# A change to a kernel

A Trainium2 kernel in raw Bass. Each change is traced through the code before it is run; then its result is given, and at the end why.

## The inputs

From the reference program:

~~~python
D_MODEL = 1024
BATCH = 1
SEQ = 256
DEPTH = 2
CHUNK = 64
Q_BLOCK = 128
RMS_EPS = 1e-6
LN_EPS = 1e-5
ROPE_THETA = 500000.0
ROPE_FRACTION = 4
DIFF_HEADS = D_MODEL // 256
DIFF_HEAD_DIM = 64
DIFF_WIDTH = DIFF_HEADS * 2 * DIFF_HEAD_DIM
CONV_CHANNELS = D_MODEL - DIFF_WIDTH
CONV_WIDTH = 31
SSM_CHANNELS = D_MODEL // 4
SSM_GROUP = 16
SSM_GROUPS = SSM_CHANNELS // SSM_GROUP
SSM_STATE = 64
DT_MIN = 1e-3
DT_MAX = 1e-1
MLA_V_DIM = 128
MLA_HEADS = (D_MODEL - SSM_CHANNELS) // MLA_V_DIM
MLA_NOPE_DIM = 128
MLA_ROPE_DIM = 64
MLA_Q_RANK = D_MODEL // 4
MLA_KV_RANK = D_MODEL // 8
MLA_ROPE_THETA = 10000.0
D_FF = -(-8 * D_MODEL // (3 * 256)) * 256
EVEN_IN = 3 * DIFF_WIDTH + 2 * CONV_CHANNELS
ODD_IN = SSM_CHANNELS + MLA_Q_RANK + MLA_KV_RANK + MLA_ROPE_DIM
GRID_W = 64
CTX_LEN = 256
HEAD_DIM = 64
NA_HEADS = 8
NA_WIN_H = 8
NA_WIN_W = 16
GQA_Q_HEADS = 8
GQA_KV_HEADS = 2
GQA_REP = GQA_Q_HEADS // GQA_KV_HEADS
NA_WIDTH = NA_HEADS * HEAD_DIM
EPS = 1e-6
def setup_inputs(seed=0):
    out = dict(first_inputs(seed))
    for name, value in second_inputs(seed + 1).items():
        if name != "x":
            out[name + "_2"] = value
    return out
def setup_inputs(seed=0):
    import zlib
    import numpy as np
    out = dict(_drawn_inputs(seed))
    spreads = {}
    factors = {'l0_mix_post': 2.814,
     'l0_subln': 3.302,
     'l0_conv_ln_g': 3.852,
     'l0_conv_ln_b': 3.678,
     'l0_ffn_pre': 3.1,
     'l0_ffn_post': 4.4,
     'l1_mix_pre': 4.204,
     'l1_mix_post': 5.059,
     'l1_a_re': 8.0,
     'l1_a_im': 2.829,
     'l1_log_dt': 3.027,
     'l1_b_re': 4.218,
     'l1_b_im': 3.778,
     'l1_c_re': 3.853,
     'l1_c_im': 4.103,
     'l1_b_glu': 8.0,
     'l1_q_norm': 8.0,
     'l1_kv_norm': 5.542,
     'l1_ffn_pre': 4.02,
     'l1_ffn_post': 6.093,
     'b_mod_2': 5.56,
     'norm1_2': 8.0,
     'na_rpb_2': 8.0,
     'q_gain_2': 8.0,
     'k_gain_2': 8.0,
     'norm2_2': 5.361,
     'final_norm_2': 2.82}
    for name, (base, spread) in spreads.items():
        noise = np.random.default_rng([zlib.crc32(name.encode()), seed]).standard_normal(out[name].shape)
        drawn = base * np.exp(spread * noise) if base else spread * noise
        out[name] = __import__('jax').numpy.asarray(drawn.astype(out[name].dtype))
    for name, factor in factors.items():
        out[name] = (out[name] * factor).astype(out[name].dtype)
    return out
~~~

## The kernel

This version passes the check below. Parts that the changes do not touch are left out, as marked.

~~~python
from contextlib import ExitStack
import numpy as np
import concourse.bass as bass
from concourse import mybir
F32 = mybir.dt.float32
F32R = mybir.dt.float32r
I32 = mybir.dt.int32
ALU = mybir.AluOpType
ACT = mybir.ActivationFunctionType
AX_X = mybir.AxisListType.X
P = 128
D = 1024
SEQ = 256
TT = SEQ // P
KD = D // P
FF = -(-8 * D // (3 * 256)) * 256
HALF = 1024
RING = 6
LINE = 24
GU_W = 256
FF_STEPS = FF // GU_W
GU_CH = KD * 2 * GU_W // HALF
DN_CH = GU_W // P
# ... lines 24 to 121 left out
class Plan:
# ... lines 123 to 127 left out
    def gemm(self, name, w, widths, at=None, pair=None, halves=1, modulated=(), k_groups=None):
# ... lines 129 to 134 left out
        tiles, col, rows = [], 0, w.shape[0] // P
# ... lines 136 to 169 left out
    def split(self, end):
        return end - sum(j < end for j in self.whole)
# ... lines 172 to 174 left out
def build(nc, a, out):
    plan = Plan()
# ... lines 177 to 216 left out
    NORMS = ["mix0", "ffn0", "mix1", "ffn1", "mix_c0", "ffn_c0", "mix_x0", "ffn_x0", "mix_c1", "mix_x1", "ffn_x1"]
    norm_no = {n: i for i, n in enumerate(NORMS)}
    RES = ["out0", "ffn0", "out1", "ffn1", "o_c0", "ffn_c0", "o_x0", "ffn_x0", "o_x1", "ffn_x1"]
    res_no = {n: i for i, n in enumerate(RES)}
    GATED = RES[4:]
    gate_no = {n: i for i, n in enumerate(GATED)}
    AHEAD = {"mix_c0": "ffn1", "mix_x0": "ffn_c0", "mix_c1": "ffn_x0"}
    EARLY = [*AHEAD, "mix_x1"]
    UNDIVIDED = {"mix0": None, "ffn0": "out0", "mix1": "ffn0", "ffn1": "out1"}
    SPREAD = ["ffn_c0", "ffn_x0", "ffn_x1"]
# ... lines 227 to 240 left out
    with ExitStack() as stack:
        def sb(name, shape, dt=F32, st=stack):
            return st.enter_context(nc.sbuf_tensor(name, shape, dt))
        def sem(name):
            return stack.enter_context(nc.semaphore(name))
# ... lines 246 to 251 left out
        rdiag = sb("rdiag", [P, TT, P])
        sb("line", [P, LINE])
        raw = sb("raw", [P, RING, HALF])
        wh = sb("wh", [P, RING, HALF], F32R)
        wl = sb("wl", [P, RING, HALF], F32R)
        X = sb("X", [P, TT, D])
        Y = sb("Y", [P, TT, D])
        xh = sb("xh", [P, KD, SEQ], F32R)
        xl = sb("xl", [P, KD, SEQ], F32R)
        xf = sb("xf", [P, 2, 512])
        gain = sb("gain", [P, D])
        hh = sb("hh", [P, DN_CH, SEQ], F32R)
        hl = sb("hl", [P, DN_CH, SEQ], F32R)
# ... lines 265 to 268 left out
        C = extra[:, :].rearrange("p (t d) -> p t d", t=TT)
# ... lines 270 to 343 left out
        early = gates[:, 0, :].rearrange("p (t d) -> p t d", t=TT)
# ... lines 345 to 352 left out
        bank = [stack.enter_context(nc.psum_tensor(f"bank{i}", [P, 512], F32)) for i in range(8)]
# ... lines 354 to 357 left out
        accb = [[bank[0], bank[1]], [bank[2], bank[3]]]
# ... lines 359 to 361 left out
        def V_(name, k=None):
            s, e = VCOL[name]
            return vec[:, s:e] if k is None else vec[:, s + k:s + k + 1]
        def R_(name):
            return row[:, RCOL[name][0]:RCOL[name][1]]
        ident = C_("ident")
# ... lines 368 to 383 left out
        sumsq, std, rstd, sumsq4, spare = scalars(TT), scalars(TT), scalars(TT), scalars(4), scalars(1)
        back, back_q, root_bias = scalars(TT), scalars(TT), scalars(TT)
        nmax, rsum, rinv, rinv2 = scalars(4), scalars(4), scalars(4), scalars(8)
        rsum2 = scalars(8)
        mx0, sm0, rv0 = scalars(16), scalars(16), scalars(16)
        lamp, lam = scalars(2), scalars(1)
        osq, osd, ors = scalars(8), scalars(8), scalars(8)
        lsq, lsd, lrs = scalars(4), scalars(4), scalars(4)
        gsq, gsd, grs = scalars(20), scalars(20), scalars(20)
        nscale, csilu, gcol = scalars(8), scalars(16), scalars(8)
        dt, mag, th, th16, kf, cs, sn, fre, fim, t8a, t8b, den = (scalars(8) for _ in range(12))
        ki = scalars(8).bitcast(I32)
# ... lines 396 to 402 stand in the diff
        raw_loaded = [sem(f"raw_loaded{i}") for i in range(RING)]
        hi_ready, lo_ready, chunk_used = sem("hi_ready"), sem("lo_ready"), sem("chunk_used")
        const_set = sem("const_set")
        norm_ss, norm_std, norm_xn = sem("norm_ss"), sem("norm_std"), sem("norm_xn")
        norm_tr, norm_col, norm_xt, xt_split = sem("norm_tr"), sem("norm_col"), sem("norm_xt"), sem("xt_split")
        evac, o_rows, res_half = sem("evac"), sem("o_rows"), sem("res_half")
        y_half, res_ss, res_std, res_done = (sem(n) for n in ("y_half", "res_ss", "res_std", "res_done"))
        silu_ready, h_ready, hid_tr, hid_split = sem("silu_ready"), sem("h_ready"), sem("hid_tr"), sem("hid_split")
        dve_step, act_step = sem("dve_step"), sem("act_step")
        c_silu, c_set, disc_a, disc_v, b_bar, b_tr, b_ev = (sem(n) for n in ("c_silu", "c_set", "disc_a", "disc_v", "b_bar", "b_tr", "b_ev"))
        lam_p, lam_e = sem("lam_p"), sem("lam_e")
        mod_row, mod_tr, mod_ready = sem("mod_row"), sem("mod_tr"), sem("mod_ready")
        glu_sig, glu_done, rope_done = sem("glu_sig"), sem("glu_done"), sem("rope_done")
        qk_tr, qk_ev, sc_done, max_done, exp_done, w_done = (sem(n) for n in ("qk_tr", "qk_ev", "sc_done", "max_done", "exp_done", "w_done"))
        wt_tr, wt_ev, pv_done, o_sq, o_std, o_norm, o_tr = (sem(n) for n in ("wt_tr", "wt_ev", "pv_done", "o_sq", "o_std", "o_norm", "o_tr"))
        u_tr, u_ev, conv_y, conv_mean, conv_sq, conv_var, conv_std, conv_xc, conv_z = (
            sem(n) for n in ("u_tr", "u_ev", "conv_y", "conv_mean", "conv_sq", "conv_var", "conv_std", "conv_xc", "conv_z"))
        lat_ss, lat_std, lat_xn, lat_tr, lat_ev = (sem(n) for n in ("lat_ss", "lat_std", "lat_xn", "lat_tr", "lat_ev"))
        ssm_ut, ssm_uev, mla_rope, mla_tr, mla_ev = (sem(n) for n in ("ssm_ut", "ssm_uev", "mla_rope", "mla_tr", "mla_ev"))
        c_neg, uq_ev, bu_done, bu_taken, x_state, y_state, y_skip, z_gelu, z_glu, z_sig = (
            sem(n) for n in ("c_neg", "uq_ev", "bu_done", "bu_taken", "x_state", "y_state", "y_skip", "z_gelu", "z_glu", "z_sig"))
        at_sc, at_max, at_exp, at_p, at_rinv, at_tr, at_ev, at_pv, at_y = (
            sem(n) for n in ("at_sc", "at_max", "at_exp", "at_p", "at_rinv", "at_tr", "at_ev", "at_pv", "at_y"))
        scale_set, bias_set, g_sq, g_std, qkv_ready, qt_tr, qt_ev = (
            sem(n) for n in ("scale_set", "bias_set", "g_sq", "g_std", "qkv_ready", "qt_tr", "qt_ev"))
        gate_sig, m_ready, m_tr, m_ev, diag_set, gate_mm, gate_set, fin_ss, fin_std, fin, fin_half, fin_root, fin_gain, fin_act, end_done = (
            sem(n) for n in ("gate_sig", "m_ready", "m_tr", "m_ev", "diag_set", "gate_mm", "gate_set", "fin_ss", "fin_std", "fin", "fin_half", "fin_root", "fin_gain", "fin_act", "end_done"))
# ... lines 430 to 436 left out
        def turn_banks(name):
            if name == "ffn0":
                return bank[2:6]
            if name == "ffn1":
                return [bank[4], bank[5], bank[6], bank[2]]
            if name in AHEAD or name.startswith("ffn"):
                return bank[4:8]
            if name == "mix_x1":
                return [bank[6], bank[7], *pair_of("in_c1", 1)]
            job = name.replace("mix_", "in_").replace("mix", "in").replace("m_", "o_")
            return [b for b in bank[0:6] if b not in pair_of(job, 0)]
# ... lines 448 to 454 stand in the diff
        @block.sync
        def _(sp):
            def load_x(half, loaded):
                for t in range(TT):
                    sp.dma_start(X[:, t, half], a["x"][t * P:t * P + P, half]).then_inc(loaded, 16)
            load_x(slice(0, D // 2), x_in)
            sp.dma_start(con[:, 0:P], a["consts"][:, 0:P]).then_inc(ident_in, 16)
            sp.dma_start(vec[:, :], a["vecs"]).then_inc(vec_in, 16)
            def slot_free(j):
                if j >= RING and j - RING in plan.whole:
                    sp.wait_ge(chunk_used, j - RING + 1)
                elif j >= RING:
                    sp.wait_ge(lo_ready, plan.split(j - RING + 1))
                    if j - RING < FIRST_LOWS:
                        sp.wait_ge(lo_first, j - RING + 1)
            def load(j):
                w, k, rows, col, width = plan.source[j]
                slot_free(j)
                dst = raw[:, j % RING, 0:rows * width].rearrange("p (k n) -> p k n", k=rows)
                src = w[k * P:(k + rows) * P, col:col + width].rearrange("(k p) n -> p k n", p=P)
                if rows > 1:
                    h = rows // 2
                    parts = [(dst[:, 0:h], src[:, 0:h]), (dst[:, h:], src[:, h:])]
                else:
                    h = width // 2
                    parts = [(dst[:, :, 0:h], src[:, :, 0:h]), (dst[:, :, h:], src[:, :, h:])]
# ... lines 481 to 492 left out
            def load_ffn(name, between=None):
                j0 = plan.first[name]
                gate, up, down = plan.source[name]
                for c in range(GU_CH):
# ... lines 497 to 500 left out
                if j0 - 1 in plan.whole:
                    sp.wait_ge(chunk_used, j0)
                with sp.Fori(0, FF_STEPS - 1) as i:
                    for c in range(GU_CH + DN_CH):
                        j = j0 + GU_CH + c
                        sp.wait_ge(lo_ready, i * RING + plan.split(j - RING + 1))
                        if c < GU_CH:
# ... lines 508 to 514 left out
            def load_ctx():
                sp.wait_ge(chunk_used, plan.mod_end[1])
# ... lines 517 to 519 left out
            for name in plan.order:
# ... lines 521 to 526 left out
                else:
                    for j in range(plan.first[name], plan.end(name)):
# ... lines 529 to 531 left out
                        if j == 3:
                            sp.dma_start(con[:, P:], a["consts"][:, P:]).then_inc(con_in, 16)
                            sp.dma_start(row[:, :], a["rows"].broadcast_to([P, NR])).then_inc(row_in, 16)
                            sp.dma_start(gain[:, :], a["post"][0:1, :].broadcast_to([P, D])).then_inc(gain_in, 16)
            sp.wait_ge(xt_split, n_split)
            sp.dma_start(fgain, a["post"][4:5, :].broadcast_to([P, D])).then_inc(fgain_in, 16)
# ... lines 538 to 552 left out
        def _(pool):
            def lo(j, n):
                s = j % RING
                pool.wait_ge(hi_ready, plan.split(j + 1))
                h = n // 2
                if j < FIRST_LOWS:
                    nc.gpsimd.tensor_tensor(wl[:, s, 0:h], raw[:, s, 0:h], words(wh)[:, s, 0:h], ALU.subtract)\
                      .then_inc(lo_ready, 1)
                    return
                nc.gpsimd.tensor_tensor(wl[:, s, 0:h], raw[:, s, 0:h], words(wh)[:, s, 0:h], ALU.subtract)
                nc.gpsimd.tensor_tensor(wl[:, s, h:n], raw[:, s, h:n], words(wh)[:, s, h:n], ALU.subtract)\
                  .then_inc(lo_ready, 1)
            for name in plan.order:
                j0 = plan.first[name]
                if name.startswith("ffn"):
                    for c in range(RING):
                        lo(j0 + c, HALF)
                    with pool.Fori(0, FF_STEPS - 1) as i:
                        for c in range(RING):
                            s = (j0 + c) % RING
                            pool.wait_ge(hi_ready, i * RING + plan.split(j0 + RING + c + 1))
                            nc.gpsimd.tensor_tensor(wl[:, s, :], raw[:, s, :], words(wh)[:, s, :], ALU.subtract)\
                              .then_inc(lo_ready, 1)
# ... lines 576 to 585 left out
        def _(act):
            at = [0]
            def hi_until(end):
                for j in range(at[0], min(end, plan.count)):
# ... lines 590 to 594 left out
                    if j >= RING:
                        act.wait_ge(chunk_used, j - RING + 1)
                    nc.scalar.activation(wh[:, s, 0:n], raw[:, s, 0:n], ACT.Copy).then_inc(hi_ready, 1)
# ... lines 598 to 622 left out
            def gated_roots(name, src):
# ... lines 624 to 634 left out
                for t in range(TT):
                    residual_done("o" + name[3:], t)
                    act.wait_ge(norm_ss, TT * n + t)
                    nc.scalar.activation(flat[:, 512:], src[:, t, 512:], ACT.Square, accum_out=sumsq[:, t:t + 1]).then_inc(norm_ss, 1)
# ... lines 639 to 641 left out
            def norm_turned(name, scale, shift):
                n, banks = norm_no[name], turn_banks(name)
                for pair in range(KD // 2):
                    act.wait_ge(norm_tr, 4 * early_no[name] + pair + 1)
                    for k in (2 * pair, 2 * pair + 1):
                        src = banks[pair][:, 256 * (k % 2):256 * (k % 2) + 256]
                        nc.scalar.activation(src, src, ACT.Identity, scale=scale(k), bias=shift(k)).then_inc(norm_xt, 1)
            def norm_high(name, gains, pairs):
                for pair in pairs:
                    if pair == 3:
                        act.wait_ge(xt_split, split_at[name] + 2)
                    for k in (2 * pair, 2 * pair + 1):
                        act.wait_ge(norm_col, KD * col_no[name] + k + 1)
                        nc.scalar.activation(xh[:, k, :], column(name, k), ACT.Identity, scale=V_(gains, k), bias=zero)\
                          .then_inc(norm_xt, 1)
            def backs_ready(name):
                act.wait_ge(norm_xn, TT * norm_no[name] + TT)
# ... lines 659 to 663 left out
            def post_bias(name):
                act.wait_ge(res_ss, 4 * res_no[name] + TT)
                step(nc.scalar.activation(root_bias, sumsq4[:, 0:TT], ACT.Identity, scale=1.0 / D, bias=eps6))
                settle()
            def post_root(name, t):
                act.wait_ge(res_ss, 4 * res_no[name] + 3 + t)
                nc.scalar.activation(std[:, t:t + 1], sumsq4[:, TT + t:TT + t + 1], ACT.Sqrt, scale=1.0 / D, bias=root_bias[:, t:t + 1])\
                  .then_inc(res_std, 1)
            def load_gain(name, next_gain):
                act.wait_ge(y_half, 4 * res_no[name] + 4)
                act.dma_start(gain[:, :], a["post"][next_gain:next_gain + 1, :].broadcast_to([P, D])).then_inc(gain_in, 16)
            def post_gemm(name):
                banks = [pair_of(name, n) for n in range(2)]
                hi_until(last_of(name, 0) + RING - 2)
                act.wait_ge(chunk_used, last_of(name, 0))
# ... lines 679 to 684 left out
                act.wait_ge(out_rows, ("out0", "out1").index(name) + 1)
                post_square(name, 1, 0, banks[1][0])
                post_root(name, 0)
                act.wait_ge(chunk_used, last_of(name, 1))
                post_square(name, 1, 1, banks[1][1])
                post_root(name, 1)
            def post_ffn(name):
# ... lines 692 to 703 left out
                act.wait_ge(chunk_used, plan.end(name))
                post_square(name, 1, 1, accb[1][1])
                post_root(name, 1)
            def residual_done(name, t):
                act.wait_ge(res_done, TT * res_no[name] + t + 1)
            def ffn(name, sg, pieces=(), ahead=lambda: None):
# ... lines 710 to 714 left out
                def silu(banks):
                    for t in range(TT):
                        nc.scalar.activation(sg[:, t, :], banks[t][:, 0:GU_W], ACT.Silu,
                                             scale=back[:, t:t + 1] if name in UNDIVIDED else 1.0).then_inc(silu_ready, 1)
                act.wait_ge(chunk_used, j0 + GU_CH)
                silu(gub0)
                j1 = j0 + RING + GU_CH
                act.wait_ge(h_ready, TT * (f * FF_STEPS + 1))
                def loop_step(j1, i):
                    def hi_in_loop(j):
                        s = j % RING
                        act.wait_ge(raw_loaded[s], i * 32 + 32 * (j // RING + 1))
                        act.wait_ge(chunk_used, i * RING + (j - RING + 1))
                        nc.scalar.activation(wh[:, s, :], raw[:, s, :], ACT.Copy).then_inc(hi_ready, 1)
                    for c in range(GU_CH):
                        hi_in_loop(j1 + c)
                    act.wait_ge(chunk_used, i * RING + (j1 + GU_CH - RING))
# ... lines 732 to 743 left out
                act.wait_ge(chunk_used, j0 + FF_CH - 2 * DN_CH)
# ... lines 745 to 798 left out
            act.wait_ge(chunk_used, last_of("in0", 4))
# ... lines 800 to 894 left out
            for i in range(3):
                hi_until(plan.tiles["uq"][i][2][0][0] + RING)
                act.wait_ge(chunk_used, plan.tiles["uq"][i][2][-1][0] + 1)
# ... lines 898 to 900 left out
            def evac_mla(b):
                act.wait_ge(mla_tr, b + 1)
                src = bank[b % 4]
# ... lines 904 to 910 left out
                else:
                    nc.scalar.activation(qrT[:, 2, :], src[:, 0:256], ACT.Copy).then_inc(mla_ev, 1)
                    ins = nc.scalar.activation(krT, src[:, 256:512], ACT.Copy)
                ins.then_inc(mla_ev, 1)
            for i in range(3):
                hi_until(plan.tiles["ukv"][i][2][0][0] + RING)
                act.wait_ge(chunk_used, plan.tiles["ukv"][i][2][-1][0] + 1)
# ... lines 918 to 949 left out
            last = [tile[2][-1][0] for tile in plan.tiles["out1"]]
# ... lines 951 to 964 left out
            def mod_norm(name, s, l, shift, meanwhile):
# ... lines 966 to 968 left out
                for k in range(KD):
                    act.wait_ge(norm_mid, KD * g + k + 1)
                    nc.scalar.activation(xh[:, k, :], column(name, k), ACT.Identity, bias=mod_col(l, shift, k, s))\
                      .then_inc(norm_xt, 1)
            def evac_qk(name, s, first=0, last=7):
                for b, (dst, src) in list(enumerate(qk_banks(name, s)))[first:last]:
                    q = qt_at[name] + b
                    act.wait_ge(qt_tr, q + 1)
                    nc.scalar.activation(dst, src[:, :].rearrange("p (a b) -> p a b", a=2), ACT.Copy).then_inc(qt_ev, 1)
# ... lines 978 to 983 left out
            def half_block(s, l, ahead=lambda: None):
                name = f"{'cx'[s]}{l}"
                if name == "x1":
                    act.wait_ge(scale_set, norm_no["mix_x1"] - 3)
# ... lines 988 to 993 left out
                else:
                    act.wait_ge(scale_set, norm_no[f"mix_{name}"] - 3)
# ... lines 996 to 1014 left out
                def exps(u):
# ... lines 1016 to 1019 left out
                    if u >= 8 and u % 4 == 0:
                        act.wait_ge(at_rinv, 2 * MH + 8 * ("c0", "x0", "x1").index(name) + u // 4 - 1)
# ... lines 1022 to 1057 left out
                ffn(f"ffn_{name}", sg2, [lambda h=h: load_bias(("c0", "x0").index(name), slice(h, h + 2)) for h in range(0, NAH, 2)]
# ... lines 1059 to 1072 left out
            def last_scaled(t, n):
# ... lines 1074 to 1076 left out
                nc.scalar.activation(half, half, ACT.Copy, scale=rstd[:, t:t + 1]).then_inc(fin_act, 1)
# ... lines 1078 to 1088 left out
        def _(dve):
# ... lines 1090 to 1094 left out
            def settle(back=0):
                dve.wait_ge(dve_step, steps[0] - back)
            def split(k, n, src, done):
                h = xh[:, k:k + n, :]
                shaped = src.rearrange("p (a b) -> p a b", a=n)
                step(v.tensor_copy(h, shaped))
                settle()
                v.tensor_tensor(xl[:, k:k + n, :], shaped, words(h), ALU.subtract).then_inc(done, 1)
            def norm_rows(name, src):
                n = norm_no[name]
                for t in range(TT):
# ... lines 1106 to 1113 stand in the diff
                dve.wait_ge(scale_set, n - 3)
                for t in range(TT):
                    dve.wait_ge(root_spread, TT * g + t + 1)
                    step(v.tensor_copy(rdiag[:, t, :], spread_bank[t][:, 0:P]))
                settle()
                for pair in range(4):
                    for k in (2 * pair, 2 * pair + 1):
                        dve.wait_ge(norm_col, KD * col_no[name] + k + 1)
                        v.scalar_tensor_tensor(out=column(name, k), in0=column(name, k), scalar=nscale[:, k:k + 1],
                                               in1=rdiag.rearrange("p t c -> p (t c)"), op0=ALU.mult, op1=ALU.mult).then_inc(norm_mid, 1)
                    for k in (2 * pair, 2 * pair + 1):
                        dve.wait_ge(norm_xt, KD * n + k + 1)
                        ins = v.scalar_tensor_tensor(out=xl[:, k, :], in0=column(name, k), scalar=shift(k), in1=words(xh)[:, k, :],
                                                     op0=ALU.add, op1=ALU.subtract)
                        ins.then_inc(xt_split, 1) if k % 2 else step(ins)
            def norm_splits(name):
                n = norm_no[name]
                for pair in range(KD // 2):
                    dve.wait_ge(norm_xt, KD * n + 2 * pair + 2)
                    split(2 * pair, 2, turn_banks(name)[pair][:, :], xt_split)
            def norm_low(name, gains, pairs):
                for pair in pairs:
                    for k in (2 * pair, 2 * pair + 1):
                        dve.wait_ge(norm_xt, KD * norm_no[name] + k + 1)
                        ins = v.scalar_tensor_tensor(out=xl[:, k, :], in0=column(name, k), scalar=V_(gains, k), in1=words(xh)[:, k, :],
                                                     op0=ALU.mult, op1=ALU.subtract)
                        ins.then_inc(xt_split, 1) if k % 2 else step(ins)
            def norm_backs(name):
                n = norm_no[name]
                for t in range(TT):
                    dve.wait_ge(norm_std, TT * n + t + 1)
                    v.reciprocal(back[:, t:t + 1], std[:, t:t + 1]).then_inc(norm_xn, 1)
                dve.wait_ge(norm_xn, TT * n + TT)
            def tile_done(name, i):
                dve.wait_ge(chunk_used, plan.tiles[name][i][2][-1][0] + 1)
# ... lines 1149 to 1154 left out
            def post(name, banks, after_halves=lambda: None):
                m, r = x_half_at[name], 4 * res_no[name]
                def branch(n, t):
                    return banks[n][t][:, :] if n == 0 else Y[:, t, 512:]
                def product(n, t):
                    dve.wait_ge(res_ss, r + 2 * n + t + 1)
                    v.tensor_tensor(branch(n, t), banks[n][t][:, :], gain[:, 512 * n:512 * n + 512], ALU.mult)\
                     .then_inc(y_half, 1)
                def root(t):
                    dve.wait_ge(res_std, r // 2 + t + 1)
                    step(v.reciprocal(rstd[:, t:t + 1], std[:, t:t + 1]))
# ... lines 1166 to 1170 left out
                dve.wait_ge(gain_in, 16 * (res_no[name] + 1))
# ... lines 1172 to 1174 left out
                dve.wait_ge(y_half, r + 2)
# ... lines 1176 to 1180 left out
                dve.wait_ge(y_half, r + 4)
# ... lines 1182 to 1191 left out
            def ffn(name, sg, h, meanwhile=None, ahead=None):
                f = FFNS.index(name)
                def hidden(banks, i=None):
                    at = lambda n: n * (f * FF_STEPS) if i is None else i * n + n * (f * FF_STEPS + 1)
                    for t in range(TT):
# ... lines 1197 to 1200 left out
                        else:
                            v.tensor_tensor(h[:, t, :], sg[:, t, :], banks[t][:, GU_W:], ALU.mult).then_inc(h_ready, 1)
                    dve.wait_ge(hid_tr, at(1) + 1)
                    src = scratch[:, :].rearrange("p (a b) -> p a b", a=DN_CH)
                    v.tensor_copy(hh[:, :, :], src).then_inc(hid_split, 1)
                    dve.wait_ge(hid_split, at(2) + 1)
                    v.tensor_tensor(hl[:, :, :], src, words(hh)[:, :, :], ALU.subtract).then_inc(hid_split, 1)
# ... lines 1208 to 1229 left out
            def low_half(j):
                n = size(j) // 2
                dve.wait_ge(hi_ready, j + 1)
                v.tensor_tensor(wl[:, j, n:2 * n], raw[:, j, n:2 * n], words(wh)[:, j, n:2 * n], ALU.subtract).then_inc(lo_first, 1)
# ... lines 1234 to 1347 left out
            def take_rotated(i, lo, scale):
                tile_done("in0", i)
                banks = pair_of("in0", i)
# ... lines 1351 to 1407 left out
            dve.wait_ge(lo_ready, plan.split(plan.end("in0")))
            conv(14)
            for qb in range(2):
                dve.wait_ge(sc_done, qb + 1)
                n, banks = ((P, (4, 5)), (SEQ, (0, 1, 2, 3)))[qb]
# ... lines 1413 to 1468 left out
            def modulation(l):
# ... lines 1470 to 1473 left out
                for c in range(4):
                    src = modbank[:, 24 * c:24 * c + 24].rearrange("p (n s) -> p n s", s=2)
# ... lines 1476 to 1636 left out
            def head_norm(name, s, l, first):
# ... lines 1638 to 1640 left out
                rows = gst_c1 if name == "c1" else gst
# ... lines 1642 to 1697 left out
            def half_block(s, l, last_addition=lambda: None, ahead=None):
# ... lines 1699 to 1702 left out
                if f"mix_{name}" in AHEAD:
                    last_addition()
                    dve.wait_ge(res_done, TT * (res_no[AHEAD[f"mix_{name}"]] + 1))
# ... lines 1706 to 1709 left out
                rows = gst_c1 if name == "c1" else gst
                norm = head_norm(name, s, l, GQH if name == "c1" else 0)
                for i, what in enumerate(tiles):
# ... lines 1713 to 1728 left out
                    if s == XS and what == 4:
                        dve.wait_ge(bias_in, 16 * NAH // 2 * (l + 1))
                        table = bias.rearrange("p h d u -> p (h d) u")
                        v.tensor_tensor(table, table, spread(C_("colmask").unsqueeze(1), NAH * 6, 64), ALU.add).then_inc(bias_set, 1)
# ... lines 1733 to 1759 left out
                def sums(c):
# ... lines 1761 to 1766 left out
                    v.tensor_copy(rspread[:, c % 2, :].rearrange("p (u d) -> p u d", d=HD),
                                  spread(rinv2[:, at:at + 4].unsqueeze(2), 4, HD)).then_inc(at_rinv, 1)
# ... lines 1769 to 1774 left out
                def y_split(pair):
                    dve.wait_ge(at_y, y_at[name] + 2 * pair + 2)
                    dve.wait_ge(chunk_used, plan.tiles[job][PRELUDE + 3][2][pair][0] + 1)
# ... lines 1778 to 1799 left out
                def gated(branch, i):
                    to, at = ((m2, Y)[branch], D * branch + 512 * i)
# ... lines 1802 to 1809 left out
                def m_split(pair):
                    dve.wait_ge(m_ev, 4 * n + pair + 1)
                    k = slice(2 * pair, 2 * pair + 2)
                    src = turn_banks(f"m_{name}")[pair][:, :].rearrange("p (a b) -> p a b", a=2)
                    v.tensor_tensor(xl[:, k, :], src, words(xh)[:, k, :], ALU.subtract).then_inc(xt_split, 1)
# ... lines 1815 to 1838 left out
            def last_gated(t, n):
                half = slice(512 * n, 512 * n + 512)
                if (t, n) == (1, 1):
                    dve.wait_ge(chunk_used, plan.end("ffn_x1"))
# ... lines 1843 to 1845 left out
            def last_addition(t, n):
                half = slice(512 * n, 512 * n + 512)
                v.tensor_tensor(X[:, t, half], accb[n][t][:, :], X[:, t, half], ALU.add).then_inc(fin_half, 1)
            def last_root(t):
                dve.wait_ge(fin_std, t + 1)
                v.reciprocal(rstd[:, t:t + 1], std[:, t:t + 1]).then_inc(fin_root, 1)
# ... lines 1852 to 1871 left out
        def _(pe):
            mm, tr = nc.tensor.matmul, nc.tensor.transpose
            def chunk_ready(j):
                pe.wait_ge(hi_ready, plan.split(j + 1))
                pe.wait_ge(lo_ready, plan.split(j + 1))
# ... lines 1877 to 1882 left out
            def x_ready(name, pairs=4):
                pe.wait_ge(xt_split, split_at[name] + pairs)
            def tile_chunk(name, i, part, shift=0, rows_done=None):
                width, parts = plan.tiles[name][i][1:]
                j, k0, rows = parts[part]
# ... lines 1888 to 1891 left out
                for r, t in by_row if rows_done else by_weight:
                    k = k0 + r
                    first, last = part == 0 and r == 0, part == len(parts) - 1 and r == rows - 1
# ... lines 1895 to 1899 left out
                ins.then_inc(chunk_used, 1)
# ... lines 1901 to 1910 left out
            def gemm(name, shift=0, x_name=None):
                for i in range(len(plan.tiles[name])):
                    if i == 1 and x_name in AHEAD:
                        pe.wait_ge(res_done, TT * (res_no[AHEAD[x_name]] + 1))
                    column_tile(name, i, shift, x_name if i == 0 else None)
            def mod_chunk(j):
                w, k0, rows, col, width = plan.source[j]
# ... lines 1918 to 1920 left out
                for r in range(rows):
                    for half in range(2):
                        k, strip = k0 + r, 32 * (2 * r + half)
                        ins = mm(modbank[strip:strip + 32, 0:SEQ], cw[:, k, c],
                                 raw[:, j % RING, r * width + SEQ * half:r * width + SEQ * half + SEQ],
                                 start=n == 0 and k < 2, stop=n == 11 and k >= KD - 2, skip_group_check=True)
                ins.then_inc(chunk_used, 1)
            def modulate(name, pieces=slice(None)):
                for j in range(plan.first[name], plan.end(name))[pieces]:
                    mod_chunk(j)
            def mod_turn(l):
                pe.wait_ge(mod_row, l + 1)
                for c in range(4):
                    half, b = divmod(c, 2)
                    ins = mm(modbank[:, 24 * c:24 * c + 24], mod_rows[:, P * b:P * b + P], C_("modsum")[:, 24 * half:24 * half + 24],
                             start=True, stop=True, skip_group_check=True)
                ins.then_inc(mod_tr, 1)
            def turn(b, src, done):
                for i in range(2):
                    for t in range(TT):
                        ins = tr(b[:, 256 * i + P * t:256 * i + P * t + P], src(i, t), ident)
                ins.then_inc(done, 1)
            def rows_turn(name, pairs=range(4)):
                n = norm_no[name]
                rows = early if name in EARLY else C if name == "ffn_c0" else X
                if name in SPREAD:
                    if 0 in pairs:
                        pe.wait_ge(res_half, TT * (gate_no[f"o{name[3:]}"] // 2 + 1))
                    else:
                        pe.wait_ge(res_done, TT * res_no[f"o{name[3:]}"] + TT)
                elif name == "mix0":
                    pe.wait_ge((x_in1, x_in)[0 in pairs], 16 * TT)
                elif name in UNDIVIDED:
                    res = UNDIVIDED[name]
                    if 0 in pairs:
                        pe.wait_ge(x_half, x_half_at[res] + TT)
                    else:
                        pe.wait_ge(res_done, TT * res_no[res] + TT)
                else:
                    pe.wait_ge(norm_xn, TT * n + TT)
                if name not in EARLY:
                    for k in range(2 * pairs[0], 2 * pairs[0] + 4):
                        for t in range(TT):
                            ins = tr(column(name, k)[:, P * t:P * t + P], rows[:, t, k * P:k * P + P], ident)
                        ins.then_inc(norm_col, 1)
                    return
                for pair in pairs:
                    if name == "mix_x1" and pair == 2:
                        pe.wait_ge(evac, plan.tile_no["in_c1"] + 2)
                    turn(turn_banks(name)[pair], lambda i, t: rows[:, t, (2 * pair + i) * P:(2 * pair + i + 1) * P], norm_tr)
            def ffn(name, h, between=lambda: None, ahead=None):
                f, j0 = FFNS.index(name), plan.first[name]
                def gate_up(j, i=None, step=0, x_name=None, chunks=range(GU_CH)):
                    more = 0 if i is None else i * RING
                    banks = gub if step else gub0
                    if step > 1:
                        pe.wait_ge(h_ready, (0 if i is None else i * TT) + TT * (f * FF_STEPS + step))
# ... lines 1978 to 1986 stand in the diff
                            for t in range(TT):
                                x = slice(t * P, t * P + P)
                                ins = product(banks[t][:, :], xh[:, k, x], xl[:, k, x], wh[:, s, w], wl[:, s, w],
                                              k == 0, k == KD - 1)
                        ins.then_inc(chunk_used, 1)
                def hidden_turn(i=None, step=0):
                    pe.wait_ge(h_ready, (0 if i is None else i * TT) + TT * (f * FF_STEPS + step + 1))
                    if f + step:
                        pe.wait_ge(hid_split, (0 if i is None else i * 2) + 2 * (f * FF_STEPS + step))
# ... lines 1996 to 2003 stand in the diff
                        ending = last and c == DN_CH - 1
                        by_row = ending and name == "ffn_x1"
                        for n, t in ((0, 0), (1, 0), (0, 1), (1, 1)) if by_row else ((0, 0), (0, 1), (1, 0), (1, 1)):
                            w, x = slice(n * 512, n * 512 + 512), slice(t * P, t * P + P)
                            ins = product(accb[n][t][:, :], hh[:, c, x], hl[:, c, x], wh[:, s, w], wl[:, s, w],
                                          first and c == 0, ending)
                            if by_row and (n, t) != (1, 1):
                                ins.then_inc(end_done, 1)
                            elif ending and (n, t) != (1, 1):
                                ins.then_inc(acc_done, 1)
                        ins.then_inc(chunk_used, 1)
                gate_up(j0, x_name=name, chunks=range(1))
                if name in UNDIVIDED:
                    x_ready(name, 2)
# ... lines 2018 to 2027 stand in the diff
                    gate_up(j1 + RING, i, 2)
                    down(j1 + RING + GU_CH, i, 1)
                    hidden_turn(i, 2)
                if ahead:
                    rows_turn(ahead, (0, 1))
                down(j0 + FF_CH - DN_CH, step=FF_STEPS - 1, last=True)
            def softmax(name, n_units, scores, p_ring, p_slots, pT, kcs, weighted, per_chunk, fill=lambda u: None):
                u0 = unit_at[name]
                if y_at[name]:
                    pe.wait_ge(at_y, y_at[name])
                def score(u):
# ... lines 2039 to 2049 left out
                for u in range(n_units):
# ... lines 2051 to 2056 left out
                    for kc in range(kcs(u)):
                        ins = tr(bank[3 + u % 2][:, kc * P:kc * P + P], p_ring[:, u % p_slots, kc * P:kc * P + P], ident)
# ... lines 2059 to 2062 left out
            def keep_pace(n):
                for _ in range(n):
                    mm(pair_of("in0", 0)[0][:, 0:P], ones[:, :], ones[:, :], start=True, stop=True, skip_group_check=True)
# ... lines 2066 to 2074 left out
            for i in range(5):
                if i >= 3:
                    pe.wait_ge(evac, plan.tile_no["in0"] + i - 2)
                for part, (j, k0, rows) in enumerate(plan.tiles["in0"][i][2]):
                    if i == 0:
                        x_ready("mix0", (k0 + rows) // 2)
# ... lines 2081 to 2103 left out
            for qb in range(2):
                n, per = ((P, 4), (SEQ, 2))[qb]
                for h in range(DHEADS):
                    for half in range(2):
                        i, c = h + DHEADS * half, slice(64 * half, 64 * half + 64)
                        b = bank[(4 if qb == 0 else 0) + i // per][:, (i % per) * n:(i % per) * n + n]
                        ins = mm(b, qkT[c, h, qb * P:qb * P + P], qkT[c, DHEADS + h, 0:n], start=True, stop=True,
                                 skip_group_check=True)
# ... lines 2112 to 2147 left out
            def normalised(at, src, done):
                for c in range(CONV_T):
                    ins = mm(scratch[:, at:at + SEQ], avg[:, :], src[:, SEQ * c:SEQ * c + SEQ], start=c == 0, stop=c == CONV_T - 1,
                             skip_group_check=True)
# ... lines 2152 to 2176 left out
            def drive(j):
                if j >= 2:
                    pe.wait_ge(bu_taken, j - 1)
                for i in range(2):
                    ins = mm(drive_bank[j % 2][:, SEQ * i:SEQ * i + SEQ], bt[i][:, j, :], uT1[:, j // 4, :], start=True, stop=True,
                             skip_group_check=True)
                ins.then_inc(bu_done, 1)
            def state(j):
                pe.wait_ge(x_state, 3 * j + 3)
                y = state_bank[:, SEQ * (j // 4):SEQ * (j // 4) + SEQ]
                for i in range(2):
                    for n, z in enumerate((z_cos, z_sin)):
                        x = z[:, SEQ * (i if n == 0 else i):SEQ * (i if n == 0 else i) + SEQ]
                        ins = mm(y, cz[i][:, j, :], x, start=j == 0 and i == 0 and n == 0, stop=j % 4 == 3 and i == 1 and n == 1,
                                 skip_group_check=True)
# ... lines 2192 to 2238 left out
            def mla_turn(b):
                if b >= 4:
                    pe.wait_ge(mla_ev, b - 3)
                def src(i, t):
# ... lines 2243 to 2259 left out
            def mla_scores(u):
# ... lines 2261 to 2266 left out
                mm(b[:, 0:n], qrT[r, h // 2, q], krT[r, 0:n], start=False, stop=True, skip_group_check=True).then_inc(at_sc, 1)
            def mla_values(h):
# ... lines 2269 to 2273 left out
                mm(mla_out[:, P:SEQ], v1[:, 1, e], w[:, 1, P:], start=False, stop=True, skip_group_check=True).then_inc(at_pv, 1)
# ... lines 2275 to 2315 left out
            def root_rows(name):
                for t in range(TT):
                    pe.wait_ge(norm_xn, TT * norm_no[name] + t + 1)
                    mm(spread_bank[t][:, 0:P], ones[:, :], rdiag[:, t, :], start=True, stop=True, skip_group_check=True)                      .then_inc(root_spread, 1)
# ... lines 2320 to 2328 left out
            def half_block(s, l, context_turn=None):
# ... lines 2330 to 2332 left out
                def qk_turn(b):
                    what, half = ([("k", 0), ("k", 1), ("gk", 0)] if name == "c1" else
                                  [("q", 0), ("q", 1), ("k", 0), ("k", 1), ("gq", 0), ("gq", 1), ("gk", 0)])[b]
                    if what in ("gq", "gk"):
                        pe.wait_ge(qkv_ready, ("c0", "x0", "c1", "x1").index(name) + 1)
                    else:
                        pe.wait_ge(evac, tile0 + (1 if name == "c1" else 3 if what == "q" else 4))
                    def src(i, t):
# ... lines 2341 to 2345 left out
                if name == "c1":
                    for i in range(3):
                        if i == 1:
                            pe.wait_ge(res_done, TT * (res_no[AHEAD["mix_c1"]] + 1))
# ... lines 2350 to 2356 left out
                for i in range(PRELUDE):
                    if i == 1 and f"mix_{name}" in AHEAD:
                        pe.wait_ge(res_done, TT * (res_no[AHEAD[f"mix_{name}"]] + 1))
# ... lines 2360 to 2373 left out
                def scores(i):
# ... lines 2375 to 2387 left out
                    for n, k in enumerate(sets):
                        for e in range(2):
# ... lines 2390 to 2392 left out
                            ins = mm(unit_bank(2 * i + e)[:, SEQ * n:SEQ * n + SEQ], lhs, rhs, start=n == 0, stop=True,
                                     skip_group_check=True)
# ... lines 2395 to 2403 left out
                def values(c):
# ... lines 2405 to 2408 left out
                    pe.wait_ge(at_rinv, 2 * MH + 8 * ("c0", "x0", "x1").index(name) + c + 1)
                    for qb in range(2):
                        tr(bank[6][:, SEQ + qb * P:SEQ + qb * P + P], rspread[:, c % 2, qb * P:qb * P + P], ident)
                    for n, k in enumerate(sets):
                        for t in range(TT):
                            kc = TT * n + t
                            for e in range(2):
                                h = 2 * (c % (NAH // 2)) + e
                                x = vv[k][:, t, HD * h:HD * h + HD] if near else gv[k][:, t, HD * (h // 4):HD * (h // 4) + HD]
                                ins = mm(bank[6][64 * e:64 * e + 64, 0:SEQ], x, pT2[:, e, kc, :],
                                         start=kc == 0, stop=kc == n_keys // P - 1, skip_group_check=True)
                                if kc == n_keys // P - 1:
                                    ins.then_inc(at_pv, 1)
                def fill(c):
# ... lines 2423 to 2428 left out
                    else:
                        x_ready(f"y_{name}", c - STEPS + 1)
# ... lines 2431 to 2447 left out
                gemm(f"pb_{name}", shift=4, x_name=f"y_{name}")
                n = ("c0", "x0", "x1").index(name)
                def m_turns(half):
                    pe.wait_ge(m_ready, TT * (2 * n + half + 1))
                    for pair in (2 * half, 2 * half + 1):
                        turn(turn_banks(f"m_{name}")[pair], lambda i, t: m2[:, t, (2 * pair + i) * P:(2 * pair + i + 1) * P], m_tr)
                m_turns(0)
                gate_rows(f"o_{name}")
                pe.wait_ge(evac, plan.tile_no[f"o_{name}"] - 2)
                for part in range(4):
                    x_ready(f"m_{name}", part + 1)
                    tile_chunk(f"o_{name}", 0, part)
                    if part == 0:
                        m_turns(1)
                gate_rows(f"ffn_{name}")
                pe.wait_ge(evac, plan.tile_no[f"o_{name}"] - 1)
# ... lines 2464 to 2469 stand in the diff
                ffn(f"ffn_{name}", h2, ahead={"c0": "mix_x0", "x0": "mix_c1"}.get(name))
            half_block(CTX, 0)
            half_block(XS, 0)
            half_block(XS, 1, half_block(CTX, 1))
def kernel(**inputs):
    import concourse.bacc as bacc
    from concourse.bass_utils import run_bass_kernel_spmd
    arrays = {n: np.ascontiguousarray(v) for n, v in lay_out(inputs).items()}
    nc = bacc.Bacc("TRN2", target_bir_lowering=False, num_devices=1)
    drams = {n: nc.dram_tensor(f"in_{n}", v.shape, mybir.dt.from_np(v.dtype), kind="ExternalInput").ap()
             for n, v in arrays.items()}
# ... lines 2481 to 2484 left out
~~~

## The check

Each version is built for the chip and then run in the instruction-level simulator with its race detector on. The run must end, and the outputs must be finite and agree with the reference within bounds. A version can fail by a data race, a semaphore race, a deadlock, NaN or inf, wrong values, a read of memory that it has not written, or a refusal by the build. The simulator fills memory that was never written with NaN and refuses most reads of bytes that still belong to an earlier tile.

## Change 1, to the kernel above

~~~diff
--- before.py
+++ after.py
@@ -396,7 +396,7 @@
         fgain = arena[:, 0:D]
         con_in, vec_in, row_in, b_in, c_in, glu_in = (sem(n) for n in ("con_in", "vec_in", "row_in", "b_in", "c_in", "glu_in"))
         x_in, ctx_in, gain_in, fgain_in, bias_in = (sem(n) for n in ("x_in", "ctx_in", "gain_in", "fgain_in", "bias_in"))
-        root_spread, norm_mid = sem("root_spread"), sem("norm_mid")
+        root_spread, norm_mid, ident_up = sem("root_spread"), sem("norm_mid"), sem("ident_up")
         out_stored, x_in1, ident_in, lo_first = sem("out_stored"), sem("x_in1"), sem("ident_in"), sem("lo_first")
         x_half, out_rows, acc_done = sem("x_half"), sem("out_rows"), sem("acc_done")
         tap_set, tap_used, tap_out = sem("tap_set"), sem("tap_used"), sem("tap_out")
@@ -448,7 +448,7 @@
         mod_rows = rdiag.rearrange("p t c -> p (t c)")
         def last_of(name, n):
             return plan.tiles[name][n][2][-1][0] + 1
-        spread_bank = bank[2:4]
+        spread_bank, ident_bank = bank[2:4], bank[0]
         def column(name, k):
             return turn_banks(name)[k % 4][:, 256 * (k // 4):256 * (k // 4) + 256]
         block = stack.enter_context(nc.Block())
@@ -1106,8 +1106,11 @@
                     dve.wait_ge(norm_std, TT * n + t + 1)
                     step(v.reciprocal(rstd[:, t:t + 1], std[:, t:t + 1]))
                     settle()
-                    to, rows = (early, src) if name in EARLY else (rdiag, ident.unsqueeze(1).broadcast_to([P, TT, P]))
-                    v.tensor_scalar(to[:, t, :], rows[:, t, :], rstd[:, t:t + 1], None, ALU.mult).then_inc(norm_xn, 1)
+                    if name in EARLY:
+                        v.tensor_scalar(early[:, t, :], src[:, t, :], rstd[:, t:t + 1], None, ALU.mult).then_inc(norm_xn, 1)
+                    else:
+                        dve.wait_ge(ident_up, SPREAD.index(name) + 1)
+                        v.tensor_scalar(rdiag[:, t, :], ident_bank[:, 0:P], rstd[:, t:t + 1], None, ALU.mult).then_inc(norm_xn, 1)
             def spread_norm(name, shift):
                 n, g = norm_no[name], SPREAD.index(name)
                 norm_rows(name, None)
@@ -1978,9 +1981,27 @@
                     for c in chunks:
                         pe.wait_ge(hi_ready, more + plan.split(j + c + 1))
                         pe.wait_ge(lo_ready, more + plan.split(j + c + 1))
+                        s = (j + c) % RING
+                        if x_name and c == 0:
+                            pe.wait_ge(norm_xt, KD * norm_no[x_name] + 2)
+                            if x_name in UNDIVIDED:
+                                pe.wait_ge(y_half, 4 * res_no[UNDIVIDED[x_name]] + 4)
+                            for k in range(2):
+                                w = slice(k * 512, k * 512 + 512)
+                                for t in range(TT):
+                                    x = slice(t * P, t * P + P)
+                                    mm(banks[t][:, :], xh[:, k, x], wh[:, s, w], start=k == 0, stop=False, skip_group_check=True)
+                                    mm(banks[t][:, :], xh[:, k, x], wl[:, s, w], start=False, stop=False, skip_group_check=True)
+                            x_ready(x_name, 1)
+                            for k in range(2):
+                                w = slice(k * 512, k * 512 + 512)
+                                for t in range(TT):
+                                    ins = mm(banks[t][:, :], xl[:, k, t * P:t * P + P], wh[:, s, w], start=False, stop=False,
+                                             skip_group_check=True)
+                            ins.then_inc(chunk_used, 1)
+                            continue
                         if x_name:
                             x_ready(x_name, c + 1)
-                        s = (j + c) % RING
                         for r in range(2):
                             k = 2 * c + r
                             w = slice(r * 512, r * 512 + 512)
@@ -1996,8 +2017,26 @@
                     turn(scratch, lambda c, t: h[:, t, c * P:c * P + P], hid_tr)
                 def down(j, i=None, step=0, first=False, last=False):
                     more = 0 if i is None else i * RING
-                    pe.wait_ge(hid_split, (0 if i is None else i * 2) + 2 * (f * FF_STEPS + step + 1))
-                    for c in range(DN_CH):
+                    split_end = (0 if i is None else i * 2) + 2 * (f * FF_STEPS + step + 1)
+                    if last:
+                        pe.wait_ge(hid_split, split_end - 1)
+                        pe.wait_ge(hi_ready, plan.split(j + 1))
+                        pe.wait_ge(lo_ready, plan.split(j + 1))
+                        s = j % RING
+                        for n in range(2):
+                            w = slice(n * 512, n * 512 + 512)
+                            for t in range(TT):
+                                x = slice(t * P, t * P + P)
+                                mm(accb[n][t][:, :], hh[:, 0, x], wh[:, s, w], start=False, stop=False, skip_group_check=True)
+                                mm(accb[n][t][:, :], hh[:, 0, x], wl[:, s, w], start=False, stop=False, skip_group_check=True)
+                        pe.wait_ge(hid_split, split_end)
+                        for n in range(2):
+                            for t in range(TT):
+                                ins = mm(accb[n][t][:, :], hl[:, 0, t * P:t * P + P], wh[:, s, n * 512:n * 512 + 512],
+                                         start=False, stop=False, skip_group_check=True)
+                        ins.then_inc(chunk_used, 1)
+                    pe.wait_ge(hid_split, split_end)
+                    for c in range(1 if last else 0, DN_CH):
                         pe.wait_ge(hi_ready, more + plan.split(j + c + 1))
                         pe.wait_ge(lo_ready, more + plan.split(j + c + 1))
                         s = (j + c) % RING
@@ -2018,10 +2057,11 @@
                     rows_turn(name, (2, 3))
                 gate_up(j0, x_name=name, chunks=range(1, GU_CH))
                 j1 = j0 + GU_CH
-                gate_up(j1, step=1, chunks=range(GU_CH // 2))
+                ahead_of_turn = GU_CH - 1 if name in UNDIVIDED else GU_CH // 2
+                gate_up(j1, step=1, chunks=range(ahead_of_turn))
                 between()
                 hidden_turn()
-                gate_up(j1, step=1, chunks=range(GU_CH // 2, GU_CH))
+                gate_up(j1, step=1, chunks=range(ahead_of_turn, GU_CH))
                 down(j1 + GU_CH, first=True)
                 hidden_turn(step=1)
                 with pe.Fori(0, FF_STEPS - 2) as i:
@@ -2464,6 +2504,7 @@
                 for part in range(4):
                     tile_chunk(f"o_{name}", 1, part, rows_done=o_rows if part == 3 else None)
                 rows_turn(f"ffn_{name}", (0, 1))
+                mm(ident_bank[:, 0:P], ident, ident, start=True, stop=True, skip_group_check=True).then_inc(ident_up, 1)
                 pe.wait_ge(gate_set, 2 * gate_no[f"ffn_{name}"] + 2)
                 rows_turn(f"ffn_{name}", (2, 3))
                 root_rows(f"ffn_{name}")
~~~

### Trace

1. The hunks, in order.
 - Semaphore `ident_up` is added.
 - `ident_bank = bank[0]` is named beside `spread_bank = bank[2:4]`.
 - `norm_rows`: non-EARLY norms wait on `ident_up` and scale the identity out of `ident_bank[:, 0:P]` into `rdiag`.
 - `gate_up`: chunk 0 of a named x starts on `norm_xt` (plus `y_half` for UNDIVIDED), with `xl` products after `x_ready(x_name, 1)`.
 - `down(last=True)`: chunk 0 starts at `split_end - 1`, and the `hl` products wait for `split_end`.
 - `ahead_of_turn`: 3 chunks instead of 2 before `between()` and `hidden_turn()` for ffn0 and ffn1.
 - `half_block`: a matmul writes `ident_bank` and increments `ident_up`.

2. Who writes the identity before DVE reads it? PE runs `mm(ident_bank[:, 0:P], ident, ident, start=True, stop=True...)`. ident.T @ ident is the identity, 128 columns, 512 bytes of a 2 KiB bank, fp32 into PSUM. DVE may read one PSUM input and write SBUF `rdiag`; the scalar `rstd` is in SBUF. All are legal.

3. Counts of `ident_up`. SPREAD is ffn_c0, ffn_x0, ffn_x1, and the tail of `half_block` runs in the order c0, x0, x1, giving 1, 2, 3. DVE waits for 1, 2, 3 through `SPREAD.index(name) + 1`. PE is the only incrementer. `norm_rows` without EARLY is reached through `spread_norm(name, None)`; the UNDIVIDED norms use `norm_backs`, so `SPREAD.index` finds its name.

4. Can this deadlock? The matmul follows `rows_turn(..., (0, 1))`, which needs `res_half`, a DVE signal. DVE reaches `norm_rows` after that signal. PE does not need `norm_xn` until `root_rows`, after the identity matmul. No cycle.

5. Is bank 0 free when PE writes the identity? The o tiles may sit in banks 0 to 5. A finished `res_half` for both rows likely implies that the half-0 banks have been consumed. The m turns were read before `x_ready(m, 4)`. These users close.

6. Does `gate_rows(f"ffn_{name}")` use bank 0? The new matmul stands before `pe.wait_ge(gate_set, 2 * gate_no[...] + 2)`. If the ffn gate rows lay in bank 0, their evacuation could be unordered with this write. The banks of `gate_rows` are left out, so the lines decide neither way; this remains a risk.

7. Who overwrites the identity? accb is banks 0 to 3. The definition of `gub0` is left out, but only banks 0 and 1 avoid every ffn `turn_banks` list and the spread banks while leaving a common pair. Its first write follows `root_rows`, where PE waits for `norm_xn` of both t. Those increments sit on the DVE reads of `ident_bank`, so the reuse is ordered.

8. `gate_up` chunk 0. `norm_xt` is incremented once per k by ACT: SPREAD norms in `mod_norm`, UNDIVIDED ones in `norm_high`. The threshold `KD * norm_no + 2` means xh k=0 and k=1 are written; DVE uses the same base `KD * n + k + 1`. For ffn0 it is 8*1+2 = 10. `xl` k=0,1 are read only after `x_ready(x_name, 1)`, whose increment is on the k=1 subtraction, the k=0 one preceding it on the DVE queue. The passing code reads both under that same count.

9. Shapes and flags of chunk 0: GU_CH = 8*512/1024 = 4, two k rows of 512 columns. k=0 uses wh 0:512 and k=1 uses 512:1024. `start=k == 0` appears only on the first matmul of each bank; the wl product and the k=1 products accumulate. Three products per k and t match the split, and stop comes with chunk 3. One `chunk_used` increment stays on the final matmul, then `continue` avoids a second.

10. Earlier x_ready also ordered the banks behind DVE's `post`. For ffn0 and ffn1, does the weaker wait leave DVE reading bank 0 or 1? `rows_turn` waited for `x_half`, so the half-0 branches are done, and `y_half` >= 4*res+4 covers the half-1 products; the products themselves follow the ACT squares through `res_ss`. For ffn0 that is y_half >= 4. The second addition takes its branch from `Y`. DVE still reading `column` for xl touches banks 2 to 5 (ffn0), 4, 5, 6, 2 (ffn1) or 4 to 7, distinct from the gate banks inferred in step 7.

11. `down(last=True)`. FF = 2816, FF_STEPS = 11, DN_CH = 2. For f=0, step=10: split_end = 22. DVE's `tensor_copy` to hh makes 21 and the subtraction to hl makes 22; hh products run at 21 and hl products at 22. Chunk 0 uses slot j % 6 with `hi_ready` and `lo_ready` at split(j+1). All starts are False, continuing accb. Then the loop runs c=1 only, with `ending` true there, so `acc_done`, `end_done` and the stop flags are unchanged. `chunk_used` rises once for each of the two chunks.

12. `ahead_of_turn` = 3: PE now takes j0+4, j0+5, j0+6 before `hidden_turn()`. Chunk j0+6 reuses the slot of j0. SP loads it in trip 0 after lo of j0; Pool's `Fori` lows it after its high. From PE, ACT needs only `chunk_used` j0+1 for its high. Could that high stand behind the hidden turn? ACT's printed sequence is `chunk_used, j0 + GU_CH`, `silu(gub0)`, then `h_ready`, with no high between. The high is therefore before silu or after `h_ready`; DVE raises `h_ready` before waiting for `hid_tr`. Neither place needs the turn.

13. The remaining gap is `between()`, which now also follows j0+6. Its body and the ACT lines 710 to 714 are left out. It already ran in mid-accumulation of the same gate banks, so its bank use is the same kind as before. A middle trip of the loop is untouched, since it uses `gate_up(..., i, 2)` without x_name.

14. Weighing. No certain fault appears. The riskiest new access is the identity write to bank 0; its DVE reads close by `ident_up`, its reuse by `norm_xn` in `root_rows`, and the older o-tile users by `res_half`. The unseen gate-row banks leave a possible race. The forecast is a pass, with a bank race as the main alternative.

Verdict before the run: it passes the check (chance of passing: 73 in 100).

### Result

The version passed the check. It also gave the right result on a Trainium2 chip.

## Why change 1 passed

A near version failed with a data race:

~~~text
PsumBankConflict: PSUM bank conflict (core 0): PE WRITE(bank1) and the earlier DVE READ(bank1) both use PSUM bank 1, partitions 0-31, and nothing orders them: the earlier instruction is DVE instruction #229 and engine PE is only synchronized with DVE instructions through #228.
Prior Instruction I-5408 : DVE TensorTensor wait:S[res_ss]>=4 out=[dt.float32@Y_set+1536:[[2048, 128], [1, 512]]] in=[dt.float32@bank1_set:[[512, 128], [1, 512]], dt.float32@gain_set+512:[[1024, 128], [1, 512]]] op=AluOpType.mult  update:S[y_half]++1
[cut]
~~~

From that version to this one:

~~~diff
--- before.py
+++ after.py
@@ -1985,4 +1985,6 @@
                         if x_name and c == 0:
                             pe.wait_ge(norm_xt, KD * norm_no[x_name] + 2)
+                            if x_name in UNDIVIDED:
+                                pe.wait_ge(y_half, 4 * res_no[UNDIVIDED[x_name]] + 4)
                             for k in range(2):
                                 w = slice(k * 512, k * 512 + 512)
~~~

The change lets ffn0's first gate matmuls start before `xl` exists. The old `x_ready(x_name, 1)` waited for a DVE subtraction, likely queued behind DVE's products in `post`, so it also protected the banks. The new `norm_xt` wait follows ACT's `xh` writes, and those need `norm_col` from PE, not the last half-1 product.

The near version lacks only the `y_half` wait. Its message names the prior instruction as DVE `TensorTensor` with `res_ss>=4`, reading bank1 and writing `Y`. For out0 (`res_no` 0) that is `product(1, 1)`: 0 + 2*1 + 1 + 1 = 4. PE was synchronised only through DVE #228, and this was #229. The PE write is likely the t=1 gate product of chunk 0 in ffn0, though the message does not name its instruction.

Here PE waits for `4 * res_no[...] + 4`, which is 4 for out0, so all four products have completed. Half 0 is covered by the `x_half` wait in `rows_turn`; its increments are not printed. For SPREAD norms, `norm_xt` follows DVE's `norm_mid`.

The deciding rule comes from the message, and the PSUM page agrees: two engines must be ordered by bank and quadrant, here partitions 0-31 of bank1. The near version on a chip is not run.

The trace in hindsight. The forecast was right. Step 10 decided it: it saw that the weaker wait loses the order behind `post` and closed it with `y_half` >= 4. One detail of step 3 is false: the printed call with `None` is `norm_rows(name, None)`, made inside `spread_norm(name, shift)`; its conclusion about the `ident_up` counts stands. Steps 4 and 5 rest on left-out lines: the increments of `res_half` are not printed, nor is it printed that the o tiles pass through `post`. Step 7 inferred the banks of `gub0`; the message's PE write to bank1 supports that. Steps 6, 12 and 13 also rest on left-out lines. The pass settles for the simulator the gate-row bank doubt of step 6 and the `between()` doubt of step 13.

To carry over. When a PE wait on a DVE semaphore is replaced by an earlier ACT one, check which DVE reads of the target PSUM banks the old wait also covered, and find the wait that now covers the last of them.
